# A change to a kernel

A Trainium2 kernel in raw Bass. Each change is traced through the code before it is run; then its result is given, and at the end why.

## The inputs

From the reference program:

~~~python
D_MODEL = 1024
BATCH = 1
SEQ = 256
DEPTH = 1
SC_WIDTH = D_MODEL
CONV_K = 3
GMLP_WIDTH = D_MODEL
GMLP_GROUPS = 8
GMLP_GROUP_DIM = GMLP_WIDTH // GMLP_GROUPS
CHUNK = 128
N_EXPERTS = 32
TOP_K = 4
D_FF = D_MODEL
SWIGLU_LIMIT = 7.0
SWIGLU_ALPHA = 1.702
MOE_BLOCK = 256
NORM_EPS = 1e-6
D_IN = 3 * SC_WIDTH + 2 * GMLP_WIDTH + 2 * D_MODEL
kernel_name = "hybrid_conv_gmlp_moe_adaln_trunk"
_drawn_inputs = setup_inputs
def setup_inputs(seed: int = 0) -> dict:
    key = jax.random.key(seed)
    ks = jax.random.split(key, 19)
    def nrm(k, shape, std):
        return jax.random.normal(k, shape, jnp.float32) * std
    return {
        "x": nrm(ks[0], (BATCH, SEQ, D_MODEL), 1.0),
        "c": nrm(ks[1], (BATCH, D_MODEL), 1.0),
        "w_ada": nrm(ks[2], (DEPTH, D_MODEL, 6 * D_MODEL), 0.5 * D_MODEL ** -0.5),
        "b_ada": nrm(ks[3], (DEPTH, 6 * D_MODEL), 0.1),
        "norm_mix_g": 1.0 + nrm(ks[4], (DEPTH, D_MODEL), 0.05),
        "w_in": nrm(ks[5], (DEPTH, D_MODEL, D_IN), D_MODEL ** -0.5),
        "conv_w": nrm(ks[6], (DEPTH, CONV_K, SC_WIDTH), CONV_K ** -0.5),
        "w_spatial": nrm(ks[7], (DEPTH, GMLP_GROUPS, CHUNK, CHUNK), CHUNK ** -0.5),
        "b_spatial": 1.0 + nrm(ks[8], (DEPTH, GMLP_GROUPS, CHUNK), 0.1),
        "ln_v_g": 1.0 + nrm(ks[9], (DEPTH, GMLP_WIDTH), 0.05),
        "w_out": nrm(ks[10], (DEPTH, D_MODEL, D_MODEL), D_MODEL ** -0.5),
        "norm_ffn_g": 1.0 + nrm(ks[11], (DEPTH, D_MODEL), 0.05),
        "router_w": nrm(ks[12], (DEPTH, D_MODEL, N_EXPERTS), D_MODEL ** -0.5),
        "router_b": nrm(ks[13], (DEPTH, N_EXPERTS), 0.01),
        "w_gate_up": nrm(ks[14], (DEPTH, N_EXPERTS, D_MODEL, 2 * D_FF), D_MODEL ** -0.5),
        "b_gate_up": nrm(ks[15], (DEPTH, N_EXPERTS, 2 * D_FF), 0.02),
        "w_down": nrm(ks[16], (DEPTH, N_EXPERTS, D_FF, D_MODEL), D_FF ** -0.5),
        "b_down": nrm(ks[17], (DEPTH, N_EXPERTS, D_MODEL), 0.02),
        "final_norm_g": 1.0 + nrm(ks[18], (D_MODEL,), 0.05),
    }
def setup_inputs(seed=0):
    import zlib
    import numpy as np
    out = dict(_drawn_inputs(seed))
    spreads = {}
    factors = {'b_spatial': 3.601, 'ln_v_g': 6.097, 'router_b': 11.754, 'b_gate_up': 8.0, 'b_down': 8.0}
    for name, (base, spread) in spreads.items():
        noise = np.random.default_rng([zlib.crc32(name.encode()), seed]).standard_normal(out[name].shape)
        drawn = base * np.exp(spread * noise) if base else spread * noise
        out[name] = __import__('jax').numpy.asarray(drawn.astype(out[name].dtype))
    for name, factor in factors.items():
        out[name] = (out[name] * factor).astype(out[name].dtype)
    return out
~~~

## The kernel

This version passes the check below. Parts that the changes do not touch are left out, as marked.

~~~python
import concourse.bass as bass
from concourse import mybir
from contextlib import ExitStack
def hybrid_trunk(nc, x_in, c_in, w_ada, b_ada, norm_mix_g, w_in, conv_w, w_spatial, b_spatial, ln_v_g,
                 w_out, norm_ffn_g, router_w, router_b, w_gate_up, b_gate_up, w_down, b_down,
                 final_norm_g, out):
    f32r = mybir.dt.float32r
    f32, i32, u32, bf16 = mybir.dt.float32, mybir.dt.int32, mybir.dt.uint32, mybir.dt.bfloat16
    ALU, ACT, AX = mybir.AluOpType, mybir.ActivationFunctionType, mybir.AxisListType
    ds = bass.ds
    P = 128
    DEPTH, D, D_IN = w_in.shape
    T = x_in.shape[1]
    E = router_w.shape[2]
    FF = w_down.shape[2]
    NG = w_spatial.shape[1]
    TOP_K = 4
    LIMIT, ALPHA, EPS = 7.0, 1.702, 1e-6
    TA = T // P
    KT = D // P
    HALF = 512
    NH = D // HALF
    CAP = 32
    MAXR = T // CAP
    NQ = P // CAP
    QC = D // NQ
    KQ = QC // P
    ALL_ROUNDS = T * TOP_K // CAP + E
    QW = HALF // P
    assert DEPTH == 1 and T == 2 * P and D == 2 * HALF and FF == D and NG == KT and E == 32
    SC_X, SC_B, SC_C, U_, V_, GATE_A, GATE_B = range(7)
# ... lines 32 to 39 left out
    PARTS = 2
# ... lines 41 to 66 left out
    with ctx:
        def sb(name, shape, dt=f32):
            return ctx.enter_context(nc.sbuf_tensor(name, shape, dt))
        def sem(name):
            return ctx.enter_context(nc.semaphore(name))
# ... lines 72 to 88 left out
        hT = trio[:, 0, :].rearrange("p (k t) -> p k t", t=T)
        x_sb = trio[:, 2, :].rearrange("p (a n) -> p a n", a=TA)
        HV = sb("HV", [P, TA, D])
        mod = sb("mod", [P, 3, HALF])
        EW = sb("EW", [P, 3 * HALF])
        b_gu = sb("b_gu", [P, HALF])
        ident = sb("ident", [P, P])
        iota = sb("iota", [P, CAP])
        pos = sb("pos", [P, TA, E])
        wts = sb("wts", [P, TA, E])
        cols = sb("cols", [P, 8 * KT])
        stat = sb("stat", [P, 56])
# ... lines 101 to 111 left out
        rw = late[:, 3 * P:3 * P + KT * E].rearrange("p (k e) -> p k e", k=KT)
        cond = late[:, 5 * P:5 * P + KT * 32].rearrange("p (k r) -> p k r", k=KT)
        stack = late[:, 7 * P:7 * P + E]
        rb = late[:, 7 * P + E:7 * P + 2 * E]
        cT = late[:, 7 * P + 2 * E:7 * P + 2 * E + KT]
        shm = late[:, 7 * P + 2 * E + KT:7 * P + 2 * E + 2 * KT]
# ... lines 118 to 120 left out
        junk = [tmp[:, D:2 * D], tmp[:, 2 * D:3 * D]]
        hf = tmp[:, D:3 * D].rearrange("p (k t) -> p k t", t=T)
        rows = EW[0:8 * KT, HALF:HALF + P]
        row_sum = stat[:, 2:3]
# ... lines 125 to 146 stand in the diff
        key, key_turned, ahead, rank_row, hit_id, hit_more = [order_row(i) for i in range(6)]
        id_row, more_row, unit_row, upto, passed, hit_round, round_row = [order_row(6 + i) for i in range(7)]
        rank_col, id_col, more_col, owner, expert_col = [stat[:, 51 + i:52 + i] for i in range(5)]
        rounds = mod[0:1, 1, 0:6 * E + 1].bitcast(i32)
        pcol = stat[:, 50:51]
# ... lines 152 to 157 stand in the diff
        SET_AT = [RING + set_of(len(piece_of) - 4 + i) for i in range(3)]
        PLACE = (R1, R2, R0, "spare", 8, 9, R3, SET_AT[1], SET_AT[2], SET_AT[0], 7, "trio")
        TURN = 2
        TURNS = (E - 2) // TURN
# ... lines 162 to 170 left out
        def gate_up_row(u, k):
# ... lines 172 to 174 left out
        def down_row(u, k):
# ... lines 176 to 181 left out
        S = work[:, 0:256].rearrange("p (a s) -> p a s", a=TA)
        Sw = work[:, 256:512].rearrange("p (a s) -> p a s", a=TA)
        gfq = work[:, 640:640 + QC]
        sel = work[:, 896:896 + P].rearrange("p (j s) -> p j s", j=4)
        hg = work[:, 1024:1024 + QC]
        hTg = work[:, 1280:1280 + QC].rearrange("p (q s) -> p q s", q=KQ)
        actT = work[:, 1536:1536 + QC].rearrange("p (q s) -> p q s", q=KQ)
        wts4 = work[:, 1536:1536 + TA * P].rearrange("p (a n) -> p a n", a=TA)
        SwT = work[:, 1792:1792 + T]
        yw = EW[:, HALF + QC:HALF + 2 * QC]
        gs, sg, ua = EW[:, 0:QC], EW[:, HALF:HALF + QC], EW[:, 2 * HALF:2 * HALF + QC]
        gfin = unit_pair(UNITS * (E - 2) + 2)[:, 0, 0:D]
        B = [ctx.enter_context(nc.psum_tensor(f"B{n}", [P, HALF], f32)) for n in range(8)]
# ... lines 195 to 201 stand in the diff
        s_slot = [sem(f"s_slot{n}") for n in range(RING + 2)]
# ... lines 203 to 219 left out
        hh_ready = sem("hh_ready"); hl_ready = sem("hl_ready")
# ... lines 221 to 231 stand in the diff
        gathered = sem("gathered"); hg_ready = sem("hg_ready"); hTg_done = sem("hTg_done")
        hTg_ready = sem("hTg_ready"); gu_done = sem("gu_done"); gmin_ready = sem("gmin_ready")
# ... lines 234 to 236 left out
        down_done = sem("down_done"); released = sem("released")
# ... lines 238 to 246 left out
        VS, NMU, VSS, VVAR, VSTD, VRST = 10, 14, 16, 18, 20, 22
        SS2, VAR2, STD2, RST2 = 24, 30, 32, 34
        SS3, VAR3, STD3, RST3 = 36, 42, 44, 46
        WARM = 49
        EPS_AT = 48
# ... lines 252 to 302 left out
        def _(sp):
            sp.dma_start(x_sb[:, :, :], x_in[0].rearrange("(a p) n -> p a n", p=P)).then_inc(s_x, 16)
            for n, (kind, s, h) in enumerate(units):
# ... lines 306 to 312 left out
                if kind == "ada" and s == 0:
                    side, kind_of = h // 2, h % 2
                    c0 = D * kind_of + HALF * side
                    src = w_ada[0].rearrange("(k p) n -> p k n", p=P)[:, :, c0:c0 + HALF]
                    dst = raw_slot(n).rearrange("p (k n) -> p k n", k=KT)
                elif kind == "ada":
                    src = ada_v[h, :, :, 4 * HALF * s:4 * HALF * (s + 1)]
                    dst = raw_slot(n).rearrange("p (k n) -> p k n", k=2)
                elif kind == "in" and s == V_:
                    src = in_v[:, 4 * h:4 * h + 4, V_ * D:V_ * D + D]
                    dst = raw_slot(n).rearrange("p (k n) -> p k n", k=4)
                else:
                    c0 = (s * D if kind == "in" else 0) + h * HALF
                    src = (in_v if kind == "in" else out_v)[:, :, c0:c0 + HALF]
                    dst = raw_slot(n).rearrange("p (k n) -> p k n", k=KT)
# ... lines 328 to 341 left out
                if n == unit_no[TABLES_FFN]:
# ... lines 343 to 345 left out
                    sp.dma_start(rw, router_w[0].rearrange("(k p) e -> p k e", p=P)).then_inc(s_rw, 16)
                    sp.dma_start(rb, router_b[0].partition_broadcast(P)).then_inc(s_rw, 16)
                    for g in range(NQ):
                        sp.dma_start(b_gu[E * g:E * g + E, :], bgu_v[g]).then_inc(s_bgu, 16)
# ... lines 350 to 356 stand in the diff
                    sp.dma_start(unit_pair(u).rearrange("p g n -> p (g n)"), gu_v[e, j]).then_inc(s_unit[u % SLOTS], 16)
                elif PLACE[u % SLOTS] == "trio":
                    sp.dma_start(unit_pair(u), dn_v[e, j - NQ]).then_inc(s_unit[u % SLOTS], 16)
                else:
                    sp.dma_start(unit_pair(u).rearrange("p g n -> p (g n)"),
                                 dn_v[e, j - NQ].rearrange("p g n -> p (g n)")).then_inc(s_unit[u % SLOTS], 16)
# ... lines 363 to 378 left out
            load(7, 1)
            sp.wait_ge(mix_part, 2)
            load(8, 1)
# ... lines 382 to 388 stand in the diff
            def expert_in(q):
                return sp.value_load(expert_at[0:1, ds(q, 1)], min_val=0, max_val=E - 1)
            def next_expert(q, u0, last=False):
                before = freed_before(q)
                e = expert_in(q + TURN)
                for j in range(UNITS - 1 if last else UNITS):
# ... lines 395 to 405 stand in the diff
            for g, s_half in enumerate((s_unit[u % SLOTS], s_last)):
                sp.dma_start(unit_pair(u)[:, g, :], dn_v[e, 1, :, g, :]).then_inc(s_half, 16)
            before = freed_before(E - 2)
            sp.wait_ge(released, before + 3)
# ... lines 410 to 416 left out
        def _(pool):
# ... lines 418 to 440 left out
            one(G_.memset(stack, 0.0), None)
            for j in range(4):
# ... lines 443 to 449 stand in the diff
                        allow_small_or_imprecise_dtypes=True), None)
            for q in range(FIXED):
# ... lines 452 to 462 stand in the diff
            pool.nop().then_inc(swT_ready, 1)
        @block.scalar
        def _(act):
            A = nc.scalar.activation
# ... lines 467 to 469 left out
            act.dma_start(rows[5 * KT:7 * KT, :], b_ada[0][0:2 * D].rearrange("(k p) -> k p", p=P)).then_inc(s_rows, 16)
# ... lines 471 to 486 left out
            def tokens_high(k):
                act.wait_ge(xnT_done, 1)
                act.wait_ge(scale_ready, k // 4 + 1)
                A(hh[:, k, :], B[k // 2][:, T * (k % 2):T * (k % 2) + T], ACT.Identity,
                  scale=scm[:, k:k + 1], bias=shm[:, k:k + 1]).then_inc(hh_ready, 1)
# ... lines 492 to 518 left out
            for h in range(NH):
                for n, s in enumerate(SECTIONS):
                    for b in range(2):
# ... lines 522 to 539 left out
                        else:
# ... lines 541 to 546 left out
                            A(sig, bank, ACT.Sigmoid).then_inc(sec_act, 1)
# ... lines 548 to 550 left out
            for h in range(NH):
# ... lines 552 to 577 stand in the diff
            A(wT, B[7][:, 0:T], ACT.Copy).then_inc(wT_ready, 1)
            def one_round(n):
                act.wait_ge(gmin_ready, n + 1)
                A(sg, gs, ACT.Sigmoid, scale=ALPHA).then_inc(sig_ready, 1)
                act.wait_ge(gathered, n + 2)
                A(halves(hg), paired(Db[:, 0:QC]), ACT.Copy).then_inc(hg_ready, 1)
                act.wait_ge(actT_done, n + 1)
                A(actT, Xb[:, 0:QC].rearrange("p (q s) -> p q s", q=KQ), ACT.Copy).then_inc(actT_ready, 1)
                act.wait_ge(swT_done, n + 1)
                A(SwT, Ub[:, 0:T], ACT.Copy).then_inc(swT_ready, 1)
            act.wait_ge(table_ready, 2)
# ... lines 589 to 593 left out
            def square(n):
# ... lines 595 to 597 left out
                A(squares[n], Yb[n // NH][n % NH][:, :], ACT.Square,
                  accum_out=stat[:, SS3 + n:SS3 + n + 1]).then_inc(x3_sq, 1)
            def deviation(a):
                act.wait_ge(x3_var, a + 1)
                A(stat[:, STD3 + a:STD3 + a + 1], stat[:, VAR3 + a:VAR3 + a + 1], ACT.Sqrt, scale=1.0 / D,
                  bias=stat[:, EPS_AT:EPS_AT + 1]).then_inc(x3_std, 1)
# ... lines 604 to 615 left out
        def _(dve):
            V = nc.vector
            steps = [0]
            def step(ins):
                steps[0] += 1
                ins.then_inc(dve_step, 1)
                dve.wait_ge(dve_step, steps[0])
# ... lines 623 to 773 left out
            dve.wait_ge(fhT_done, 1)
            st_ = B[6][:, :].rearrange("p (q j r) -> p j q r", q=QW, j=4)
            V.tensor_copy(shm.rearrange("p (j q) -> p j q", j=NH), st_[:, 2:4, :, 0]).then_inc(fhT_ready, 1)
            dve.wait_ge(s_gffn, 16 * NH)
            dve.wait_ge(mod_ready, 2)
            V.scalar_tensor_tensor(mod[0:64, 2, :], mod[0:64, 2, :], 1.0, gffn, ALU.add, ALU.mult).then_inc(fs_row, 1)
            dve.wait_ge(fs_row, 1)
            for g in range(NQ):
# ... lines 782 to 789 stand in the diff
                dve.wait_ge(mix_done, n + 1)
                dve.wait_ge(gm_sb, 4 * (h + 1))
                step(V.tensor_tensor(HV[:, a, cs], B[n][:, :], gate[h], ALU.mult))
                V.tensor_tensor(x_sb[:, a, cs], x_sb[:, a, cs], HV[:, a, cs], ALU.add).then_inc(x2_ready, 1)
                dve.wait_ge(x2_ready, n + 1)
# ... lines 795 to 839 stand in the diff
            def select(e):
                for a in range(TA):
                    V.tensor_scalar(S[:, a, :].rearrange("p (g s) -> p g s", g=NQ), iota[:, :].unsqueeze(1).broadcast_to([P, NQ, CAP]),
                                    pos[:, a, ds(e, 1)], None, ALU.is_equal).then_inc(s_ready, 1)
            def select_weighted(e):
                for a in range(TA):
                    V.tensor_scalar(Sw[:, a, :].rearrange("p (g s) -> p g s", g=NQ), iota[:, :].unsqueeze(1).broadcast_to([P, NQ, CAP]),
                                    pos[:, a, ds(e, 1)], wts[:, a, ds(e, 1)], ALU.is_equal, ALU.mult).then_inc(sw_ready, 1)
            def select_bias(e):
                V.tensor_copy(sel, ident[:, :].rearrange("p (g e) -> p g e", g=NQ)[:, :, ds(e, 1)].broadcast_to([P, NQ, CAP])).then_inc(sel_ready, 1)
# ... lines 850 to 869 stand in the diff
            step(V.tensor_scalar(ahead, key, key_turned[:, 0:1], 0.0, ALU.is_gt, ALU.add, accum_out=rank_col))
            step(V.transpose(key_turned, rank_at))
            step(V.transpose(rank_row, rank_col.broadcast_to([P, E])))
            step(V.scalar_tensor_tensor(hit_more, rank_row, key_turned[:, 0:1], nover, ALU.is_equal, ALU.mult, accum_out=more_col))
# ... lines 874 to 876 left out
            V.tensor_copy(expert_at, id_row[0:1, :]).then_inc(order_ready, 1)
# ... lines 878 to 890 left out
            def one_round(n):
                e = dve.value_load(expert_of[0:1, ds(n + 1, 1)], min_val=0, max_val=E - 1)
                dve.wait_ge(gathered, n + 1)
                dve.wait_ge(pos_moved, n + 1)
                select(e)
                dve.wait_ge(gu_done, n + 1)
                V.tensor_scalar(halves(gs), paired(GU[:, 0:QC]), LIMIT, None, ALU.min).then_inc(gmin_ready, 1)
                V.tensor_scalar(halves(ua), paired(GU[:, QC:2 * QC]), LIMIT, -LIMIT, ALU.min, ALU.max).then_inc(clip_done, 1)
                dve.wait_ge(sig_ready, n + 1)
                V.tensor_tensor(gs, gs, sg, ALU.mult).then_inc(gs_ready, 1)
                dve.wait_ge(gs_ready, n + 1)
                dve.wait_ge(clip_done, n + 1)
                V.scalar_tensor_tensor(ua, ua, 1.0, gs, ALU.add, ALU.mult).then_inc(act_ready, 1)
                dve.wait_ge(hTg_done, n + 2)
                V.tensor_copy(hTg, G[:, 0:QC].rearrange("p (q s) -> p q s", q=KQ)).then_inc(hTg_ready, 1)
                dve.wait_ge(swT_done, n + 1)
                select_weighted(e)
                select_bias(e)
                dve.wait_ge(sw_ready, TA * n + 2 * TA)
                V.tensor_scalar(pos[:, :, ds(e, 1)], pos[:, :, ds(e, 1)], -float(CAP), None, ALU.add).then_inc(pos_moved, 1)
                dve.wait_ge(down_done, n + 1)
                V.tensor_tensor(yw, Db[:, 0:QC], gfq, ALU.mult).then_inc(yw_ready, 1)
# ... lines 913 to 936 left out
            output(1, 0)
# ... lines 938 to 944 stand in the diff
            def piece_ready(q):
# ... lines 946 to 950 left out
            def keep_warm(n, bank):
                for _ in range(n):
                    TR(bank[:, 0:P], ident[:, :], ident[:, :])
# ... lines 954 to 1087 left out
            def spread(dst, i, j, signal):
                rows_ = slice(32 * j, 32 * j + 32)
                M(dst[:, :], ident[rows_, 32 * j:32 * j + 1].broadcast_to([32, P]), mod[rows_, i, :], start=True, stop=True).then_inc(signal, 1)
            def turn_x(h, a):
                for q in range(QW):
# ... lines 1093 to 1108 stand in the diff
                    for a in range(TA):
                        for k in ks:
# ... lines 1111 to 1116 left out
                        elif a == TA - 1 and ks[0] == 0:
                            t.then_inc(mix_part, 1)
                        if h == NH - 1 and a == 0 and ks[0] == 0:
                            pe.wait_ge(fs_row, 1)
# ... lines 1121 to 1169 stand in the diff
                        t = M(Db[CAP * g:CAP * g + CAP, 0:QC], S[:, a, CAP * g:CAP * g + CAP], HV[:, a, g * QC:(g + 1) * QC],
                              start=(a == 0), stop=(a == TA - 1))
                t.then_inc(gathered, 1)
            def turn(dst, src, signal):
                for q in range(KQ):
                    t = TR(dst[:, P * q:P * q + P], src[:, P * q:P * q + P], ident[:, :])
                t.then_inc(signal, 1)
            def open_sum(a, h):
# ... lines 1178 to 1204 stand in the diff
                    if k % per == 0:
                        pe.wait_ge(s_unit[u % SLOTS], 16 * (USES * turns + unit_uses(u)))
                    if split and k == KT - KQ:
                        pe.wait_ge(s_last, 16)
                    for g in range(NQ):
                        w = rows_of(u, k % per)
                        o = dst[CAP * g:CAP * g + CAP, :]
                        if rows_of is gate_up_row:
                            w = strip(w, g)
                            o = o.rearrange("p (s c q) -> p s c q", s=2, q=KQ)
# ... lines 1215 to 1233 stand in the diff
                            rows_ = slice(CAP * g, CAP * g + CAP)
                            M(Yb[a][h][:, (g % 2) * QC:(g % 2) * QC + QC], SwT[rows_, a * P:(a + 1) * P], yw[rows_, :],
                              start=False, stop=True, skip_group_check=True).then_inc(y_all if last and q == 1 else spread_out, 1)
# ... lines 1237 to 1256 stand in the diff
                turn(G, hg, hTg_done)
                pe.wait_ge(sw_ready, TA * n + TA)
                pe.wait_ge(swT_ready, n + 1)
                for a in range(TA):
# ... lines 1261 to 1285 stand in the diff
def kernel(**inputs):
# ... lines 1287 to 1301 left out
~~~

## The check

Each version is built for the chip and then run in the instruction-level simulator with its race detector on. The run must end, and the outputs must be finite and agree with the reference within bounds. A version can fail by a data race, a semaphore race, a deadlock, NaN or inf, wrong values, a read of memory that it has not written, or a refusal by the build. The simulator fills memory that was never written with NaN and refuses most reads of bytes that still belong to an earlier tile. The race detector takes semaphore waits and drains, with what follows from them, as order. Queue order serves between TensorE's matmuls and transposes, except in the row-tile case below; on another engine it does not order a compute instruction's write after an earlier compute instruction's read, whatever the distance. It also counts as data races, when nothing orders them, two engines on one PSUM bank and 32-partition quadrant, reads included; two matmuls from different row tiles of one tiling mode into one bank and quadrant; and two Pool instructions in which different Q7 cores both read or both write the same 16 partitions, the cores being counted from each operand's start partition. A wait on an engine's compute instruction covers its earlier compute instructions. Most reads of SBUF or PSUM bytes last written under another tensor's name are refused, padding included.

## Change 1, to the kernel above

~~~diff
--- before.py
+++ after.py
@@ -125,22 +125,24 @@
         gffn = EW[0:64, 2 * HALF:3 * HALF]
         gffn_all = EW[:, 2 * HALF:3 * HALF]
         gate = [sig, stmp]
-        b_dn = EW[:, 0:HALF]
-        part = EW[:, 2 * HALF:2 * HALF + T]
+        b_raw, b_dn = EW[:, 0:HALF], mod[:, 2, :]
+        part = EW[:, 2 * HALF:2 * HALF + T + P]
+        sq_junk = EW[:, HALF:2 * HALF]
         wT = EW[:, 2 * HALF + T:2 * HALF + 2 * T]
-        onehot = mod[:, 0, 0:8 * E].rearrange("p (n e) -> p n e", e=E)
-        logits = mod[:, 0, 8 * E:10 * E].rearrange("p (a e) -> p a e", a=TA)
-        mask = mod[:, 0, 10 * E:11 * E].bitcast(bf16).rearrange("p (a e) -> p a e", a=TA)
+        LW = E + 4
+        ABSENT, TAKEN = -3.0e38, -2.0e38
+        zap = mod[:, 0, 0:2 * LW].rearrange("p (a e) -> p a e", a=TA)
+        expd = mod[:, 0, 3 * E:5 * E].rearrange("p (a e) -> p a e", a=TA)
+        logits = mod[:, 0, 8 * E:8 * E + 2 * LW].rearrange("p (a e) -> p a e", a=TA)
+        mask = mod[:, 0, 11 * E:12 * E].bitcast(bf16).rearrange("p (a e) -> p a e", a=TA)
         top = mod[:, 0, 12 * E:12 * E + 16].rearrange("p (a j) -> p a j", a=TA)
-        topi = mod[:, 0, 12 * E + 16:12 * E + 32].bitcast(u32).rearrange("p (a j) -> p a j", a=TA)
-        topf = mod[:, 0, 12 * E + 32:12 * E + 48].rearrange("p (a j) -> p a j", a=TA)
-        topw = mod[:, 0, 12 * E + 48:12 * E + 56].rearrange("p (a j) -> p a j", a=TA)
-        negm = mod[:, 0, 12 * E + 56:12 * E + 58]
-        esum = mod[:, 0, 12 * E + 58:12 * E + 60]
-        shl = mod[:, 0, 12 * E + 64:13 * E + 64]
+        negm = mod[:, 0, 12 * E + 16:12 * E + 18]
+        esum = mod[:, 0, 12 * E + 18:12 * E + 20]
+        shl = mod[:, 0, 13 * E:14 * E]
+        chosen = mod[:, 0, 14 * E:16 * E].rearrange("p (a e) -> p a e", a=TA)
         over = mod[:, 0, 0:E * (MAXR - 1)].rearrange("p (e m) -> p e m", e=E)
         nover = mod[:, 0, E * (MAXR - 1):E * MAXR]
-        FIXED = 2
+        FIXED = 3
         def order_row(i):
             return mod[:, 0, E * i:E * i + E] if i < 7 else mod[:, 0, E * (i + 1):E * (i + 2)]
         handicap, rank_at = mod[:, 1, 7 * E:8 * E], mod[:, 1, 8 * E:9 * E]
@@ -152,6 +154,7 @@
         n_rounds = rounds[:, 0:E]
         freed = rounds[:, E:2 * E]
         total = rounds[:, 2 * E:2 * E + 1]
+        freed_first = rounds[:, 2 * E + 1:2 * E + 2]
         expert_of = rounds[:, 3 * E:3 * E + ALL_ROUNDS + 1]
         expert_at = rounds[:, 5 * E + 1:6 * E + 1]
         UNITS = 6
@@ -195,7 +198,9 @@
         Yb = [B[0:NH], B[NH:2 * NH]]
         GU, Ub, Db, Xb = B[4], B[5], B[6], B[7]
         G = GU[:, 0:QC]
-        ranks = B[4][:, 0:3 * E]
+        ranks = B[7][:, T:T + 3 * E]
+        lg = [B[a][:, 0:E] for a in range(TA)]
+        lg_shift = B[0][:, E:2 * E]
         s_x = sem("s_x"); s_rows = sem("s_rows"); s_bada_rest = sem("s_bada_rest"); s_first = [sem(f"s_first{c}") for c in range(PARTS)]; s_ada_top = sem("s_ada_top"); s_gffn = sem("s_gffn")
         s_ws = sem("s_ws"); s_bs = sem("s_bs"); s_lng = s_rw = sem("s_rw")
         s_bgu = sem("s_bgu"); s_bdn = sem("s_bdn"); s_gfin = sem("s_gfin"); s_out = sem("s_out")
@@ -221,11 +226,11 @@
         mix_done = sem("mix_done"); gm_sb = sem("gm_sb")
         x2_ready = sem("x2_ready"); xs_ready = sem("xs_ready"); x2_sq = sem("x2_sq"); x2_var = sem("x2_var"); x2_std = sem("x2_std")
         fs_row = sem("fs_row"); fs_done = sem("fs_done"); fh_done = sem("fh_done")
-        fhT_done = sem("fhT_done"); fhT_ready = sem("fhT_ready"); shl_done = sem("shl_done"); shl_ready = sem("shl_ready"); h2_ready = sem("h2_ready"); h2T_done = sem("h2T_done"); h2T_act = sem("h2T_act"); h2T_dve = sem("h2T_dve")
+        fhT_done = sem("fhT_done"); fhT_ready = sem("fhT_ready"); h2_ready = sem("h2_ready"); h2T_done = sem("h2T_done"); h2T_act = sem("h2T_act")
         part_done = sem("part_done"); part_ready = sem("part_ready"); lg_done = sem("lg_done")
         top_ready = sem("top_ready"); exp_done = sem("exp_done"); mask_ready = sem("mask_ready")
         wts_ready = sem("wts_ready"); rank_done = sem("rank_done"); wT_done = sem("wT_done")
-        wT_ready = sem("wT_ready"); table_ready = sem("table_ready"); order_ready = sem("order_ready"); list_ready = sem("list_ready"); c_order = sem("c_order"); x_added = sem("x_added"); y_zero = sem("y_zero"); pos_moved = sem("pos_moved"); over_ready = sem("over_ready")
+        wT_ready = sem("wT_ready"); table_ready = sem("table_ready"); order_ready = sem("order_ready"); list_ready = sem("list_ready"); c_order = sem("c_order"); negm_ready = sem("negm_ready"); w4_ready = sem("w4_ready"); first_ready = sem("first_ready"); absent_set = sem("absent_set"); y_zero = sem("y_zero"); pos_moved = sem("pos_moved"); over_ready = sem("over_ready")
         yw_ready = sem("yw_ready"); spread_out = sem("spread_out"); c_eps = sem("c_eps"); gf_used = sem("gf_used")
         s_unit = [sem(f"s_unit{n}") for n in range(SLOTS)]; s_last = sem("s_last")
         s_ready = sem("s_ready"); sw_ready = sem("sw_ready"); sel_ready = sem("sel_ready")
@@ -350,7 +355,7 @@
                     sp.wait_ge(cols_ready, 1)
                     for i in range(TA * NH):
                         h_dn = i % NH
-                        sp.dma_start(b_dn[E * i:E * i + E, :], b_down[0][:, h_dn * HALF:(h_dn + 1) * HALF]).then_inc(s_bdn, 16)
+                        sp.dma_start(b_raw[E * i:E * i + E, :], b_down[0][:, h_dn * HALF:(h_dn + 1) * HALF]).then_inc(s_bdn, 16)
             def load(u, e):
                 j = u % UNITS
                 if j < NQ:
@@ -382,7 +387,7 @@
             sp.wait_ge(mix_done, TA * NH)
             load(9, 1)
             load(10, 1)
-            sp.wait_ge(x_added, 1)
+            sp.wait_ge(spread_out, NQ)
             load(11, 1)
             def freed_before(q):
                 return sp.value_load(freed[0:1, ds(q, 1)], min_val=0, max_val=UNITS * ALL_ROUNDS)
@@ -395,11 +400,15 @@
                     sp.wait_ge(released, before + (j + 1))
                     load(u0 + j, e)
                 return before, e
+            sp.wait_ge(first_ready, 1)
+            before = sp.value_load(freed_first, min_val=0, max_val=UNITS * ALL_ROUNDS)
+            for j in range(UNITS):
+                sp.wait_ge(released, before + (j + 1))
+                load(j, FIXED - 1)
             sp.wait_ge(order_ready, 2)
             with sp.Fori(0, TURNS - 1) as i:
-                for r in range(TURN):
-                    next_expert(TURN * i + r, UNITS * r)
-            next_expert(E - 2 - TURN, 0)
+                for q in range(1, TURN + 1):
+                    next_expert(TURN * i + q, UNITS * (q % TURN))
             before, e = next_expert(E - 1 - TURN, UNITS, last=True)
             u = UNITS * E - 1
             sp.wait_ge(released, before + UNITS)
@@ -443,7 +452,8 @@
                 v = stack[32 * j:32 * j + 32, :]
                 one(G_.affine_select(out=v, in_=v, compare_op=ALU.not_equal, fill=1.0,
                                      base=0, pattern=[[-1, E]], channel_multiplier=1), c_late if j == 3 else None)
-            pool.wait_ge(lg_done, 1)
+            pool.wait_ge(lg_done, TA)
+            pool.wait_ge(x2_sq, TA * NH)
             one(G_.memset(yw, 0.0), y_zero)
             one(G_.memset(SwT, 0.0), y_zero)
             one(G_.iota(handicap, pattern=[[-1, E]], base=0, channel_multiplier=0,
@@ -452,11 +462,12 @@
                 one(G_.memset(handicap[:, q:q + 1], float(E * E * (FIXED - q))), None)
             one(G_.iota(rank_at[:, 0:FIXED], pattern=[[1, FIXED]], base=0, channel_multiplier=0,
                         allow_small_or_imprecise_dtypes=True), None)
-            thirds = rank_at[:, FIXED:E].rearrange("p (g t) -> p t g", t=3)
             few = (E - FIXED) // 3
+            thirds = rank_at[:, FIXED:FIXED + 3 * few].rearrange("p (g t) -> p t g", t=3)
+            over_thirds = rank_at[:, FIXED + 3 * few:E]
             MILD = 2
             for to, n, step, base in ((thirds[:, 0, 0:MILD], MILD, 1, FIXED + few - MILD), (thirds[:, 0, MILD:few], few - MILD, 1, FIXED),
-                                      (thirds[:, 1, :], few, -1, E - 1), (thirds[:, 2, :], few, 1, FIXED + few)):
+                                      (thirds[:, 1, :], few, -1, E - 1), (over_thirds, E - FIXED - 3 * few, 1, FIXED + 2 * few), (thirds[:, 2, :], few, 1, FIXED + few)):
                 one(G_.iota(to, pattern=[[step, n]], base=base, channel_multiplier=0,
                             allow_small_or_imprecise_dtypes=True), c_order if base == FIXED + few else None)
             pool.nop().then_inc(yw_ready, 1)
@@ -552,26 +563,36 @@
                 for q in range(4):
                     A(gate[h][32 * q:32 * q + 32, :], mod[32 * h:32 * h + 32, 1, :], ACT.Copy).then_inc(gm_sb, 1)
             A(stat[:, WARM:WARM + 1], stat[:, VVAR:VVAR + 1], ACT.Sqrt).then_inc(act_step, 1)
+            def turned(h, a):
+                act.wait_ge(h2T_done, TA * h + a + 1)
+                A(hT[:, QW * h:QW * h + QW, a * P:(a + 1) * P], B[TA * h + a][:, :].rearrange("p (k t) -> p k t", t=P), ACT.Copy).then_inc(h2T_act, 1)
             for n in range(TA * NH):
                 act.wait_ge(x2_ready, n + 1)
                 a, h = n % TA, n // TA
-                A(gffn_all, x_sb[:, a, h * HALF:(h + 1) * HALF], ACT.Square,
+                A(sq_junk, x_sb[:, a, h * HALF:(h + 1) * HALF], ACT.Square,
                   accum_out=stat[:, SS2 + 2 * a + h:SS2 + 2 * a + h + 1]).then_inc(x2_sq, 1)
                 act.wait_ge(x2_sq, n + 1)
                 if n == TA - 1:
                     for a2 in range(TA):
-                        act.wait_ge(h2T_done, a2 + 1)
-                        A(hT[:, 0:QW, a2 * P:(a2 + 1) * P], B[a2][:, :].rearrange("p (k t) -> p k t", t=P), ACT.Copy).then_inc(h2T_act, 1)
+                        turned(0, a2)
+                if n == TA:
+                    turned(1, 0)
+            act.wait_ge(part_done, 1)
+            A(part, B[6][:, 0:T + P], ACT.Copy).then_inc(part_ready, 1)
             act.wait_ge(x2_var, 1)
-            A(stat[:, STD2:STD2 + TA], stat[:, VAR2:VAR2 + TA], ACT.Sqrt).then_inc(x2_std, 1)
-            act.wait_ge(h2T_done, 4)
-            A(hT[:, QW:KT, P:T], B[3][:, :].rearrange("p (k t) -> p k t", t=P), ACT.Copy).then_inc(h2T_act, 1)
-            act.wait_ge(part_done, 1)
-            A(part, B[6][:, 0:T], ACT.Copy).then_inc(part_ready, 1)
-            act.wait_ge(top_ready, 1)
+            act.wait_ge(c_eps, 1)
+            A(stat[:, STD2:STD2 + TA], stat[:, VAR2:VAR2 + TA], ACT.Sqrt, scale=1.0 / D,
+              bias=stat[:, EPS_AT:EPS_AT + 1]).then_inc(x2_std, 1)
+            turned(1, 1)
             for a in range(TA):
-                A(topw[:, a, :], top[:, a, 0:TOP_K], ACT.Exp, bias=negm[:, a:a + 1],
-                  accum_out=esum[:, a:a + 1]).then_inc(exp_done, 1)
+                act.wait_ge(top_ready, a + 1)
+                A(negm[:, a:a + 1], top[:, a, 0:1], ACT.Copy, scale=-1.0).then_inc(negm_ready, 1)
+                act.wait_ge(negm_ready, a + 1)
+                A(expd[:, a, :], logits[:, a, 0:E], ACT.Exp, bias=negm[:, a:a + 1]).then_inc(exp_done, 1)
+            act.wait_ge(wts_ready, 1)
+            for a in range(TA):
+                A(wts4[:, a, :].rearrange("p (r e) -> p r e", e=E), chosen[:, a, :].unsqueeze(1).broadcast_to([P, P // E, E]),
+                  ACT.Copy, scale=esum[:, a:a + 1]).then_inc(w4_ready, 1)
             act.wait_ge(gathered, 1)
             A(halves(hg), paired(Db[:, 0:QC]), ACT.Copy).then_inc(hg_ready, 1)
             act.wait_ge(wT_done, 1)
@@ -782,8 +803,11 @@
                 V.tensor_copy(gfq[CAP * g:CAP * g + CAP, :], mod[64 + 32 * (g // 2):96 + 32 * (g // 2), 2, (g % 2) * QC:(g % 2) * QC + QC]).then_inc(gf_used, 1)
             dve.wait_ge(s_bdn, 16 * TA * NH)
             step(V.tensor_copy(gffn_all[0:2 * E, :], mod[2 * E:4 * E, 2, :]))
-            step(V.tensor_tensor(b_dn[0:2 * E, :], b_dn[0:2 * E, :], gffn_all[0:2 * E, :], ALU.mult))
-            V.tensor_tensor(b_dn[2 * E:4 * E, :], b_dn[2 * E:4 * E, :], mod[2 * E:4 * E, 2, :], ALU.mult).then_inc(gf_used, 1)
+            dve.wait_ge(gf_used, NQ)
+            step(V.tensor_tensor(b_dn[2 * E:4 * E, :], b_raw[2 * E:4 * E, :], mod[2 * E:4 * E, 2, :], ALU.mult))
+            dve.wait_ge(fs_done, NH)
+            V.tensor_tensor(b_dn[0:2 * E, :], b_raw[0:2 * E, :], gffn_all[0:2 * E, :], ALU.mult).then_inc(gf_used, 1)
+            V.memset(logits[:, :, E:LW], ABSENT).then_inc(absent_set, 1)
             for n in range(TA * NH):
                 a, h = n % TA, n // TA
                 cs = slice(h * HALF, (h + 1) * HALF)
@@ -795,45 +819,34 @@
                 dve.wait_ge(fs_done, h + 1)
                 V.tensor_tensor(HV[:, a, cs], x_sb[:, a, cs], B[6 + h][:, :], ALU.mult).then_inc(xs_ready, 1)
             dve.wait_ge(x2_sq, TA * NH)
-            step(V.tensor_tensor(stat[:, VAR2:VAR2 + TA], stat[:, SS2:SS2 + 4:2], stat[:, SS2 + 1:SS2 + 4:2], ALU.add))
-            V.tensor_scalar(stat[:, VAR2:VAR2 + TA], stat[:, VAR2:VAR2 + TA], 1.0 / D, EPS, ALU.mult, ALU.add).then_inc(x2_var, 1)
-            dve.wait_ge(h2T_done, 3)
-            V.tensor_copy(hT[:, QW:KT, 0:P], B[2][:, :].rearrange("p (k t) -> p k t", t=P)).then_inc(h2T_dve, 1)
+            V.tensor_tensor(stat[:, VAR2:VAR2 + TA], stat[:, SS2:SS2 + 4:2], stat[:, SS2 + 1:SS2 + 4:2], ALU.add).then_inc(x2_var, 1)
             dve.wait_ge(x2_std, 1)
             step(V.reciprocal(stat[:, RST2:RST2 + TA], stat[:, STD2:STD2 + TA]))
             def h_norm(h, a):
                 cs = slice(h * HALF, (h + 1) * HALF)
                 dve.wait_ge(fh_done, h + 1)
                 V.scalar_tensor_tensor(HV[:, a, cs], HV[:, a, cs], stat[:, RST2 + a:RST2 + a + 1], B[4 + h][:, :], ALU.mult, ALU.add).then_inc(h2_ready, 1)
+            def choose(a):
+                dve.wait_ge(lg_done, a + 1)
+                if a == 0:
+                    step(V.tensor_tensor(shl, lg_shift, rb, ALU.add))
+                step(V.scalar_tensor_tensor(logits[:, a, 0:E], lg[a], stat[:, RST2 + a:RST2 + a + 1], shl, ALU.mult, ALU.add))
+                V.max(top[:, a, :], logits[:, a, 0:E]).then_inc(top_ready, 1)
+                dve.wait_ge(top_ready, a + 1)
+                step(V.memset(top[:, a, TOP_K:8], ABSENT))
+                step(V.match_replace(zap[:, a, :], top[:, a, :], logits[:, a, :], TAKEN))
+                V.tensor_tensor(mask[:, a, :], zap[:, a, 0:E], logits[:, a, 0:E], ALU.not_equal).then_inc(mask_ready, 1)
+            def keep_chosen(a):
+                dve.wait_ge(exp_done, a + 1)
+                dve.wait_ge(mask_ready, a + 1)
+                step(V.scalar_tensor_tensor(chosen[:, a, :], expd[:, a, :], 1.0, mask[:, a, :], ALU.mult, ALU.mult, accum_out=esum[:, a:a + 1]))
             h_norm(0, 0)
+            dve.wait_ge(absent_set, 1)
+            choose(0)
+            choose(1)
             h_norm(0, 1)
             h_norm(1, 0)
-            dve.wait_ge(shl_done, 1)
-            V.tensor_tensor(shl, B[0][:, 0:E], rb, ALU.add).then_inc(shl_ready, 1)
-            dve.wait_ge(shl_ready, 1)
-            dve.wait_ge(lg_done, 1)
-            for a in range(TA):
-                step(V.scalar_tensor_tensor(logits[:, a, :], B[6][:, T + a * E:T + (a + 1) * E], stat[:, RST2 + a:RST2 + a + 1],
-                                            shl, ALU.mult, ALU.add))
-            for a in range(TA):
-                step(V.max(top[:, a, :], logits[:, a, :]))
-            V.tensor_scalar(negm, top[:, :, 0], -1.0, None, ALU.mult).then_inc(top_ready, 1)
-            for a in range(TA):
-                step(V.max_index(topi[:, a, :], top[:, a, :], logits[:, a, :]))
-            step(V.tensor_copy(topf, topi))
-            oh = onehot.rearrange("p (a j) e -> p a j e", a=TA)
-            for a in range(TA):
-                step(V.tensor_tensor(oh[:, a], iota[:, 0:E].unsqueeze(1).broadcast_to([P, TOP_K, E]),
-                                     topf[:, a, 0:TOP_K].unsqueeze(2).broadcast_to([P, TOP_K, E]), ALU.is_equal))
-            for a in range(TA):
-                V.tensor_reduce(mask[:, a, :], oh[:, a].rearrange("p j e -> p e j"), AX.X, ALU.max).then_inc(mask_ready, 1)
-            h_norm(1, 1)
-            dve.wait_ge(exp_done, TA)
             dve.wait_ge(mask_ready, TA)
-            step(V.reciprocal(esum, esum))
-            step(V.tensor_tensor(topw, topw, esum.unsqueeze(2).broadcast_to([P, TA, TOP_K]), ALU.mult))
-            for a in range(TA):
-                step(V.tensor_tensor(oh[:, a], oh[:, a], topw[:, a, :].unsqueeze(2).broadcast_to([P, TOP_K, E]), ALU.mult))
             dve.wait_ge(rank_done, 1)
             step(V.scalar_tensor_tensor(pos[:, :, :], ranks[:, 0:TA * E].rearrange("p (a e) -> p a e", a=TA), 1.0, mask, ALU.add, ALU.mult))
             step(V.tensor_scalar(pos[:, :, :], pos[:, :, :], -1.0, None, ALU.add))
@@ -850,20 +863,24 @@
             dve.wait_ge(c_iota, 1)
             dve.wait_ge(c_ident, 1)
             select(0)
+            h_norm(1, 1)
             for a in range(TA):
-                V.tensor_reduce(wts[:, a, :], oh[:, a].rearrange("p j e -> p e j"), AX.X, ALU.add).then_inc(wts_ready, 1)
-            dve.wait_ge(wts_ready, TA)
-            V.tensor_copy(wts4.rearrange("p a (r e) -> p a r e", e=E), wts[:, :, :].unsqueeze(2).broadcast_to([P, TA, P // E, E])).then_inc(wts_ready, 1)
+                keep_chosen(a)
+            V.reciprocal(esum, esum).then_inc(wts_ready, 1)
+            dve.wait_ge(wts_ready, 1)
             step(V.scalar_tensor_tensor(over, ranks[:, TA * E:TA * E + E].unsqueeze(2).broadcast_to([P, E, MAXR - 1]), 1.0 / CAP,
                                         iota[:, 1:MAXR].unsqueeze(1).broadcast_to([P, E, MAXR - 1]), ALU.mult, ALU.is_gt))
             step(V.tensor_reduce(nover, over, AX.X, ALU.add))
             V.tensor_scalar(n_rounds[:, 0:FIXED], nover[0:1, 0:FIXED], 1.0, None, ALU.add).then_inc(table_ready, 1)
+            V.tensor_scalar(freed_first, nover[0:1, 0:1], float(UNITS), None, ALU.mult).then_inc(first_ready, 1)
+            dve.wait_ge(hTg_done, 1)
+            V.tensor_copy(hTg, G[:, 0:QC].rearrange("p (q s) -> p q s", q=KQ)).then_inc(hTg_ready, 1)
+            select_bias(0)
+            V.tensor_tensor(wts[:, :, :], chosen, esum.unsqueeze(2).broadcast_to([P, TA, E]), ALU.mult).then_inc(wts_ready, 1)
+            dve.wait_ge(wts_ready, 2)
             select_weighted(0)
-            select_bias(0)
             dve.wait_ge(sw_ready, TA)
             V.tensor_scalar(pos[:, :, 0:1], pos[:, :, 0:1], -float(CAP), None, ALU.add).then_inc(pos_moved, 1)
-            dve.wait_ge(hTg_done, 1)
-            V.tensor_copy(hTg, G[:, 0:QC].rearrange("p (q s) -> p q s", q=KQ)).then_inc(hTg_ready, 1)
             dve.wait_ge(c_order, 1)
             step(V.scalar_tensor_tensor(key, nover, float(E), handicap, ALU.mult, ALU.add))
             step(V.transpose(key_turned, key))
@@ -938,7 +955,7 @@
         @block.tensor
         def _(pe):
             M = nc.tensor.matmul
-            WARM_FIRST, WARM_SPLIT, WARM_RANK = 40, 8, 16
+            WARM_FIRST, WARM_SPLIT = 40, 8
             TR = nc.tensor.transpose
             def arrived(n):
                 pe.wait_ge(*landed(n))
@@ -1093,16 +1110,25 @@
                     k = QW * h + q
                     t = TR(B[TA * h + a][:, P * q:P * q + P], HV[:, a, k * P:(k + 1) * P], ident[:, :])
                 t.then_inc(h2T_done, 1)
-            def route(ks):
+            def route_early():
+                for k in range(4):
+                    M(B[6][32 * k:32 * k + 32, 0:T], rw[:, k, :], hT[:, k, :], start=True, stop=True)
+                for k in range(KT):
+                    j = k % 4
+                    t = M(B[6][32 * j:32 * j + 32, T:T + P], rw[:, k, :], shm[:, k:k + 1].broadcast_to([P, P]), start=(k < 4), stop=(k >= 4))
+                t.then_inc(part_done, 1)
+            def route(a, ks):
                 for k in ks:
-                    j = k % 4
-                    t = M(B[6][32 * j:32 * j + 32, 0:T], rw[:, k, :], hT[:, k, :], start=(k < 4), stop=(k >= 4))
+                    t = M(lg[a], hT[:, k, a * P:(a + 1) * P], rw[:, k, :], start=(a == 0 and k == 4), stop=(a == 1 and k == KT - 1))
                 return t
+            def residual(a, h):
+                M(Yb[a][h][:, :], ident[:, :], x_sb[:, a, h * HALF:(h + 1) * HALF],
+                  start=True, stop=True, skip_group_check=True).then_inc(spread_out, 1)
             pe.wait_ge(c_late, 1)
             pe.wait_ge(mod_ready, 1)
             pe.wait_ge(sec_act, act_bank(NH - 1, GATE_A, 1))
             for h in range(NH):
-                for ks in (range(0, 4), range(4, 6), range(6, 8)):
+                for ks in ((range(0, 4), range(4, 6), range(6, 8)) if h == 0 else (range(0, 4), range(4, 8))):
                     q = V_ALL + HALVES + 2 * h + ks[0] // 4
                     piece_ready(q)
                     rows_h, rows_l = [in_set(w, q).rearrange("p (k n) -> p k n", n=HALF) for w in (wh, wl)]
@@ -1121,49 +1147,45 @@
                             pe.wait_ge(fhT_ready, 1)
                             for i in range(NH):
                                 spread(B[6 + i], 2, i, fs_done)
+                        if h == NH - 1 and a == 0 and ks[0] == 4:
+                            pe.wait_ge(xs_ready, TA)
+                            for a2 in range(TA):
+                                turn_x(0, a2)
                     if h == 0 and ks[0] == 0:
                         pe.wait_ge(sec_act, act_bank(NH - 1, GATE_B, 1))
                         pe.wait_ge(sp_used, NG // 2)
                         for q in range(QW):
                             t = TR(B[6][:, P * q:P * q + P], mod[:, 1, P * q:P * q + P], ident[:, :])
                         t.then_inc(fhT_done, 1)
-                    if h == NH - 1 and ks[0] == 4:
-                        pe.wait_ge(xs_ready, TA)
-                        for a in range(TA):
-                            turn_x(0, a)
                 if h == 0:
                     for i in range(NH):
                         spread(B[4 + i], 1, 2 + i, fh_done)
-            pe.wait_ge(h2T_act, 2)
+            pe.wait_ge(xs_ready, TA + 1)
+            turn_x(1, 0)
+            pe.wait_ge(h2T_act, TA)
             pe.wait_ge(s_rw, 32)
-            route(range(0, 4))
-            for k in range(KT):
-                t = M(B[0][:, 0:E], shm[:, k:k + 1].broadcast_to([P, P]), rw[:, k, :], start=(k == 0), stop=(k == KT - 1))
-            t.then_inc(shl_done, 1)
-            for a in range(TA):
-                pe.wait_ge(xs_ready, TA + a + 1)
-                turn_x(1, a)
-            pe.wait_ge(h2T_dve, 1)
-            pe.wait_ge(h2T_act, 3)
-            route(range(4, 8)).then_inc(part_done, 1)
-            keep_warm(5, B[1])
+            route_early()
+            pe.wait_ge(h2T_act, TA + 1)
+            route(0, (4, 5))
+            pe.wait_ge(xs_ready, TA + 2)
+            turn_x(1, 1)
+            route(0, (6, 7))
             pe.wait_ge(part_ready, 1)
-            for a in range(TA):
-                t = M(B[6][:, T + a * E:T + (a + 1) * E], part[:, a * P:(a + 1) * P], stack, start=True, stop=True)
-            t.then_inc(lg_done, 1)
-            pe.wait_ge(shl_ready, 1)
-            for a in range(TA):
-                for h in range(NH):
-                    t = M(Yb[a][h][:, :], ident[:, :], x_sb[:, a, h * HALF:(h + 1) * HALF],
-                          start=True, stop=True, skip_group_check=True)
-            t.then_inc(x_added, 1)
+            M(lg[0], part[:, 0:P], stack, start=False, stop=True)
+            M(lg_shift, part[:, T:T + P], stack, start=True, stop=True).then_inc(lg_done, 1)
+            M(lg[1], part[:, P:T], stack, start=True, stop=False)
+            pe.wait_ge(h2T_act, TA + 2)
+            route(1, range(4, 8)).then_inc(lg_done, 1)
+            residual(1, 0)
             pe.wait_ge(mask_ready, TA)
-            pe.wait_ge(h2_ready, TA)
             M(ranks[:, 0:E], below, mask[:, 0, :], start=True, stop=True)
             M(ranks[:, E:2 * E], below, mask[:, 1, :], start=True, stop=False)
             M(ranks[:, E:2 * E], ones, mask[:, 0, :], start=False, stop=True)
             M(ranks[:, 2 * E:3 * E], ones, mask[:, 0, :], start=True, stop=False)
             M(ranks[:, 2 * E:3 * E], ones, mask[:, 1, :], start=False, stop=True).then_inc(rank_done, 1)
+            residual(1, 1)
+            residual(0, 0)
+            residual(0, 1)
             def gather():
                 for a in range(TA):
                     for g in range(NQ):
@@ -1178,27 +1200,21 @@
                 rows_ = slice(E * (NH * a + h), E * (NH * a + h) + E)
                 M(Yb[a][h][:, :], wT[rows_, a * P:(a + 1) * P], b_dn[rows_, :],
                   start=False, stop=True, skip_group_check=True).then_inc(spread_out, 1)
-            keep_warm(WARM_RANK, B[7])
             pe.wait_ge(s_ready, TA)
             pe.wait_ge(h2_ready, TA * NH)
             gather()
-            pe.wait_ge(wts_ready, TA + 1)
+            pe.wait_ge(hg_ready, 1)
+            turn(G, hg, hTg_done)
+            pe.wait_ge(w4_ready, TA)
+            pe.wait_ge(table_ready, 1)
             for a in range(TA):
                 t = TR(B[7][:, a * P:(a + 1) * P], wts4[:, a, :], ident[:, :])
             t.then_inc(wT_done, 1)
-            pe.wait_ge(hg_ready, 1)
-            pe.wait_ge(table_ready, 1)
-            turn(G, hg, hTg_done)
-            pe.wait_ge(wT_ready, 1)
-            pe.wait_ge(gf_used, NQ + 1)
-            for a in range(TA):
-                for h in range(NH):
-                    open_sum(a, h)
             pe.wait_ge(y_zero, 2)
             pe.wait_ge(s_bgu, 16 * NQ)
             rnd = pe.alloc_register("pe_round")
             pe.reg_mov(rnd, 0)
-            def stream(dst, src, rows_of, u0, turns, first, split=False):
+            def stream(dst, src, rows_of, u0, turns, split=False, after_first=None):
                 per = KQ if rows_of is gate_up_row else 2 * KQ
                 for k in range(KT):
                     u = u0 + k // per
@@ -1215,19 +1231,21 @@
                         else:
                             w = w[:, g * QC:(g + 1) * QC]
                         t = M(o, src[:, k % KQ, CAP * (k // KQ):CAP * (k // KQ) + CAP], w,
-                              start=(first and k == 0), stop=(k == KT - 1))
+                              start=(k == 0), stop=(k == KT - 1))
                     if k % per == per - 1 and k < KT - 1:
                         t.then_inc(released, 1)
+                    if k == per - 1 and after_first is not None:
+                        after_first()
                 return t
             def bias():
                 pairs = b_gu[:, :].rearrange("p (c j q) -> p c j q", j=2, q=KQ)
                 for g in range(NQ):
                     for s in range(2):
                         M(GU[CAP * g:CAP * g + CAP, s * QC:(s + 1) * QC].rearrange("p (c q) -> p c q", q=KQ),
-                          sel[:, NH * s + g // 2, :], pairs[:, :, g % 2, :], start=(s == 0), stop=False)
-            def scatter(n, last=False):
+                          sel[:, NH * s + g // 2, :], pairs[:, :, g % 2, :], start=False, stop=False)
+            def scatter(n, biased, last=False):
                 for q in range(2):
-                    pe.wait_ge(spread_out, 2 * NQ * n + NQ * (q + 1))
+                    pe.wait_ge(spread_out, 2 * NQ * n + NQ * (q + 1 + biased))
                     for a in range(TA):
                         for h in range(NH):
                             g = 2 * h + (q + a) % 2
@@ -1237,20 +1255,21 @@
             def wait_outputs(n):
                 pe.wait_ge(yw_ready, n + 1)
                 pe.wait_ge(swT_ready, n + 1)
-            def one_round(r, turns, split):
+            def one_round(r, turns, biased, split):
                 n = pe.snap(rnd, min_val=0, max_val=ALL_ROUNDS)
                 u0 = UNITS * r
-                pe.wait_ge(sel_ready, n + 1)
                 pe.wait_ge(hTg_ready, n + 1)
-                bias()
-                stream(GU, hTg, gate_up_row, u0, turns, False).then_inc(gu_done, 1)
+                def bias_now():
+                    pe.wait_ge(sel_ready, n + 1)
+                    bias()
+                stream(GU, hTg, gate_up_row, u0, turns, after_first=bias_now).then_inc(gu_done, 1)
                 pe.wait_ge(yw_ready, n + 1)
                 pe.wait_ge(s_ready, TA * n + 2 * TA)
                 gather()
                 pe.wait_ge(gu_done, n + 1)
                 pe.nop().then_inc(released, 1)
                 wait_outputs(n)
-                scatter(n)
+                scatter(n, biased)
                 pe.wait_ge(act_ready, n + 1)
                 turn(Xb, ua, actT_done)
                 pe.wait_ge(hg_ready, n + 2)
@@ -1261,25 +1280,32 @@
                     t = TR(Ub[:, a * P:(a + 1) * P], Sw[:, a, :], ident[:, :])
                 t.then_inc(swT_done, 1)
                 pe.wait_ge(actT_ready, n + 1)
-                stream(Db[:, 0:QC], actT, down_row, u0 + NQ, turns, True, split).then_inc(down_done, 1)
+                stream(Db[:, 0:QC], actT, down_row, u0 + NQ, turns, split).then_inc(down_done, 1)
                 pe.wait_ge(down_done, n + 1)
                 pe.nop().then_inc(released, 1)
                 pe.reg_add(rnd, rnd, 1)
-            def expert(e, r, turns, split=False):
+            def expert(e, r, turns, biased=0, split=False):
                 more = pe.value_load(n_rounds[0:1, ds(e, 1)], min_val=1, max_val=MAXR)
                 with pe.Fori(0, more):
-                    one_round(r, turns, split)
+                    one_round(r, turns, biased, split)
             with nc.Fori(0, TURNS, engines=[pe.engine], hint_back_edge=True) as i:
                 for r in range(TURN):
                     expert(TURN * i + r, r, i)
                 pe.wait_ge(order_ready, 3)
-            expert(E - 2, 0, TURNS)
-            expert(E - 1, 1, TURNS, split=True)
+            pe.wait_ge(wT_ready, 1)
+            pe.wait_ge(gf_used, NQ + 1)
+            n = pe.snap(rnd, min_val=0, max_val=ALL_ROUNDS)
+            pe.wait_ge(spread_out, 2 * NQ * n + NQ)
+            for a in range(TA):
+                for h in range(NH):
+                    open_sum(a, h)
+            expert(E - 2, 0, TURNS, biased=1)
+            expert(E - 1, 1, TURNS, biased=1, split=True)
             n = pe.snap(rnd, min_val=0, max_val=ALL_ROUNDS)
             pe.wait_ge(swT_ready, n + 1)
             pe.wait_ge(hTg_ready, n + 1)
             wait_outputs(n)
-            scatter(n, last=True)
+            scatter(n, 1, last=True)
 _INS = ["x", "c", "w_ada", "b_ada", "norm_mix_g", "w_in", "conv_w", "w_spatial", "b_spatial", "ln_v_g",
         "w_out", "norm_ffn_g", "router_w", "router_b", "w_gate_up", "b_gate_up", "w_down", "b_down",
         "final_norm_g"]
~~~

### Trace

1. Hunks in order.
- Views: `b_raw` = EW[:, 0:512], `b_dn` moves to mod[:, 2, :], `part` grows to EW 1024:1408, `sq_junk` = EW 512:1024; new `zap`, `expd`, `chosen`, padded `logits` in mod[:, 0]; FIXED 3.
- `freed_first` = rounds[65].
- `ranks` moves to B[7][:, 256:352]; `lg[a]` = B[a][:, 0:32]; `lg_shift` = B[0][:, 32:64].
- Semaphores: adds negm_ready, w4_ready, first_ready, absent_set; drops shl_done, shl_ready, h2T_dve, x_added.
- SP: b_down lands in `b_raw`; load(11) waits spread_out 4; expert 2 loaded separately; loop shifted by one.
- Pool: waits lg_done 2 and x2_sq 4; rank_at iotas reshaped.
- ACT: all four `turned` copies, part copy, Sqrt with scale and bias, negm, Exp, wts4.
- DVE: b_dn product, `choose`, `keep_chosen`, reordered table work.
- PE: `route_early`, `route(a, ks)`, `residual`, bias after the first unit, open_sum moved behind the loop.

2. Layout in mod[:, 0]: zap 0:72, expd 96:160, logits 256:328, mask 352:384, top 384:400, negm 400:402, esum 402:404, shl 416:448, chosen 448:512. These are disjoint. `over` (0:224) reuses zap and expd only after the stepped `keep_chosen` reads, which waited exp_done. `hit_round` (384:416), which overlaps esum, is written after `dve.wait_ge(c_order, 1)`; ACT reads esum for wts4. The order exists through the hTg path only if ACT's wts4 precedes it: DVE waits hTg_done 1, PE waited hg_ready 1, and ACT's hg copy follows the wts4 copies. A wait on an engine's compute instruction covers its earlier compute instructions, so this closes.

3. The `b_dn` product. It overwrites mod[64:128, 2] after `dve.wait_ge(gf_used, NQ)` covers the gfq reads and the stepped gffn_all copy. It overwrites mod[0:64, 2] after `dve.wait_ge(fs_done, NH)` covers both spreads. Both inputs start in the same quadrant (64 with 64, 0 with 0). This wait now stands before DVE's mix loop. PE issues the spreads at h=1, a=0, ks 0, needing only fs_row and fhT_ready, both raised earlier, so no cycle forms in the printed lines.

4. `sq_junk` overlaps `sig`/`stmp` possibly; their definitions are left out. `part` overwrites gffn_all: the last DVE read precedes xs_ready, PE waits xs_ready 3, then part_done. Ordered.

5. `route_early` in B[6], quadrant j. First loop: start=True on columns 0:256. Second loop k=0..3: start=True on columns 256:384 clears the bank's bits in quadrant j, data kept. k=4..7 accumulate on 256:384, whose bits were just set. Columns 0:256 are finished. B[6] was read by DVE for n=0,1 (`B[6 + h]`, h=0), covered by xs_ready 2. Correct. ACT's copy of B[6] meets no other engine there: DVE at n=2,3 reads B[7].

6. The flags on lg[0] in B[0]. `route(0, (4, 5))`: k=4 has `start=(a == 0 and k == 4)` True, k=5..7 accumulate. `M(lg[0], part[:, 0:P], stack, start=False, stop=True)` adds the early part. `M(lg_shift, ..., start=True)` then clears the bits, but lg[0] is complete. B[0] was last read by turned(0,0), covered by `h2T_act, TA`.

7. The flags on lg[1] in B[1]. `M(lg[1], part[:, P:T], stack, start=True, stop=False)` opens the group; `route(1, range(4, 8))` has start False for a=1 and accumulates after `pe.wait_ge(h2T_act, TA + 2)`. Sum correct. During this DVE's choose(0) reads B[0], and ACT's turned(1,1) reads B[3]. Different banks.

8. Can ACT, PE and DVE wait in a cycle? ACT at n=2 waits h2T_done 3 (PE turn_x(1,0), needs xs_ready 3). ACT n=3 squares, waits part_done (PE route_early, needs h2T_act 2), then x2_var (DVE after x2_sq 4), Sqrt, then turned(1,1) needs h2T_done 4 (PE needs h2T_act 3, xs_ready 4). All are met. turn_x(1,1) writes B[3], read by DVE at n=3 before xs_ready 4; turn_x(1,0) writes B[2] after xs_ready 3. No cycle.

9. `residual`. residual(1,0) writes Yb[1][0] = B[2], last read by turned(1,0), covered by h2T_act 4. residual(1,1) writes B[3], same cover. residual(0,0) writes B[0] and residual(0,1) writes B[1], read by DVE in choose(0) and choose(1); `pe.wait_ge(mask_ready, TA)` precedes them and covers those reads. spread_out reaches 4, matching the earlier four open_sum increments; scatter with biased=0 waits 8n+4 and 8n+8; after the loop four open_sum increments add 4, matched by `biased`. open_sum waits 8n+4, all increments so far.

10. `ranks` in B[7]. PE writes after mask_ready 2, which covers DVE's reads of B[7] at n=2,3. The transposes of wts4 into B[7][:, 0:256] share the bank with DVE's reads of ranks; the last read is the `over` step, before table_ready 1, and PE waits `table_ready, 1`. Closed.

11. The removed wait `pe.wait_ge(h2_ready, TA)` guarded B[4] for ranks. `turn(G, hg, ...)` into B[4] now follows `h2_ready, TA * NH`. h_norm(1,1) waits only fh_done, so gather proceeds.

12. wts4 shares work[1536:1792] with actT. ACT writes wts4, PE reads it after w4_ready 2, ACT waits wT_done before later rounds. ACT reads esum after `wts_ready, 1`; DVE raises wts_ready to 1, waits, later to 2, both from one engine. `wT` (EW 1280:1536) overlaps `part` (to 1408), whose PE reads precede wT_done. wT must now survive until after the loop: `ua` is EW 1024:1280, `yw` 768:1024, `gs` 0:256, `sg` 512:768. None reaches 1280. `b_dn` in mod[:, 2] survives, which is why it left EW. Pool's yw memset over sq_junk waits x2_sq 4.

13. `choose`. `V.max` writes top; ACT reads `top[:, a, 0:1]` after top_ready while DVE memsets `top[:, a, 4:8]`: disjoint bytes. match_replace with four real values and four ABSENT values against four ABSENT pads yields a mask of four. `zap` overwrites mod[:, 0, 0:72], formerly onehot. Does ACT's Exp see logits written? top_ready a+1 follows the stepped write. In the printed lines the pad memset into mod[:, 0, 288:292] happens earlier than any former write there; earlier readers of mod[:, 0] are left out. Copy with an AP scale (`scale=esum[...]`) on ACT: the Trainium skill does not say whether the build accepts it.

14. k=0 start=True per quadrant g over the 512 columns; bias follows with start=False after k=1 and accumulates; later k accumulate. Is GU free at k=0? The removed early `sel_ready, n+1` wait goes, but `hTg_ready, n + 1` covers DVE's read of G and its earlier gs/ua reads.

15. SP. `freed_first` = nover[0]*6, so waits are before+1..6, matching freed_before(0)=6*(rounds-1). Loop i=0..13 gives q=1..28 with slots 6,0; then q=29 at slot 6. Experts 3..31 load. rank_at: few=9, thirds 3:30, over_thirds ranks 21,22; thirds cover 10,11, 3..9, 31..23, 12..20: a permutation. The c_order iota (base 12) is last; base 10, 3, 31, 21 differ. rounds[65] lies between total and expert_of (96).

16. Weighing. No printed line shows a fault. The riskiest new access is the wts4 transpose into B[7] beside DVE's ranks reads, closed by `pe.wait_ge(table_ready, 1)`. Remaining risk lies in unseen readers of sq_junk and mod[:, 0] and in the build's view of the ACT Copy. The forecast is a pass.

Verdict before the run: it passes the check (chance of passing: 62 in 100).

### Result

The version passed the check. It also gave the right result on a Trainium2 chip.

## Why change 1 passed

A near version failed with a data race:

~~~text
PsumBankConflict: PSUM bank conflict (core 0): Activation READ(B6) and the earlier PE WRITE(B6) both use PSUM bank 6, partitions 0-31, and nothing orders them: the earlier instruction is PE instruction #1523 and engine Activation is only synchronized with PE instructions through #1521.
Prior Instruction I-3079 :  PE Matmult out=[dt.float32@B6_set+384:[[512, 128], [1, 32]]] in=[dt.float32@tmp_set+6688:[[8192, 128], [1, 32]], dt.float32@trio_set+1280:[[6144, 128], [1, 128]]] start_tensor_calc=False stop_tensor_calc=False tile_size=(128, 128) tile_position=(0, 0) 
[cut]
~~~

From that version to this one (the hunks that bear on the fault; 2 others are left out):

~~~diff
--- before.py
+++ after.py
@@ -200,6 +200,6 @@
         G = GU[:, 0:QC]
         ranks = B[7][:, T:T + 3 * E]
-        lg = B[6][:, T + P:T + P + 2 * E].rearrange("p (a e) -> p a e", a=TA)
-        lg_shift = B[6][:, T + P + 2 * E:T + P + 3 * E]
+        lg = [B[a][:, 0:E] for a in range(TA)]
+        lg_shift = B[0][:, E:2 * E]
         s_x = sem("s_x"); s_rows = sem("s_rows"); s_bada_rest = sem("s_bada_rest"); s_first = [sem(f"s_first{c}") for c in range(PARTS)]; s_ada_top = sem("s_ada_top"); s_gffn = sem("s_gffn")
         s_ws = sem("s_ws"); s_bs = sem("s_bs"); s_lng = s_rw = sem("s_rw")
@@ -832,5 +831,5 @@
                 if a == 0:
                     step(V.tensor_tensor(shl, lg_shift, rb, ALU.add))
-                step(V.scalar_tensor_tensor(logits[:, a, 0:E], lg[:, a, :], stat[:, RST2 + a:RST2 + a + 1], shl, ALU.mult, ALU.add))
+                step(V.scalar_tensor_tensor(logits[:, a, 0:E], lg[a], stat[:, RST2 + a:RST2 + a + 1], shl, ALU.mult, ALU.add))
                 V.max(top[:, a, :], logits[:, a, 0:E]).then_inc(top_ready, 1)
                 dve.wait_ge(top_ready, a + 1)
@@ -1119,7 +1118,7 @@
                     t = M(B[6][32 * j:32 * j + 32, T:T + P], rw[:, k, :], shm[:, k:k + 1].broadcast_to([P, P]), start=(k < 4), stop=(k >= 4))
                 t.then_inc(part_done, 1)
-            def route(a, ks, first=False):
+            def route(a, ks):
                 for k in ks:
-                    t = M(lg[:, a, :], hT[:, k, a * P:(a + 1) * P], rw[:, k, :], start=(first and k == ks[0]), stop=(not first and k == KT - 1))
+                    t = M(lg[a], hT[:, k, a * P:(a + 1) * P], rw[:, k, :], start=(a == 0 and k == 4), stop=(a == 1 and k == KT - 1))
                 return t
             def residual(a, h):
@@ -1168,15 +1167,15 @@
             route_early()
             pe.wait_ge(h2T_act, TA + 1)
-            route(0, (4, 5), first=True)
+            route(0, (4, 5))
             pe.wait_ge(xs_ready, TA + 2)
             turn_x(1, 1)
             route(0, (6, 7))
             pe.wait_ge(part_ready, 1)
-            M(lg[:, 0, :], part[:, 0:P], stack, start=False, stop=True)
+            M(lg[0], part[:, 0:P], stack, start=False, stop=True)
             M(lg_shift, part[:, T:T + P], stack, start=True, stop=True).then_inc(lg_done, 1)
-            M(lg[:, 1, :], part[:, P:T], stack, start=True, stop=False)
+            M(lg[1], part[:, P:T], stack, start=True, stop=False)
             pe.wait_ge(h2T_act, TA + 2)
             route(1, range(4, 8)).then_inc(lg_done, 1)
-            residual(0, 0)
+            residual(1, 0)
             pe.wait_ge(mask_ready, TA)
             M(ranks[:, 0:E], below, mask[:, 0, :], start=True, stop=True)
@@ -1185,7 +1184,7 @@
             M(ranks[:, 2 * E:3 * E], ones, mask[:, 0, :], start=True, stop=False)
             M(ranks[:, 2 * E:3 * E], ones, mask[:, 1, :], start=False, stop=True).then_inc(rank_done, 1)
+            residual(1, 1)
+            residual(0, 0)
             residual(0, 1)
-            residual(1, 0)
-            residual(1, 1)
             def gather():
                 for a in range(TA):
~~~

The weak place is B[6] between `route_early()` and ACT's `A(part, B[6][:, 0:T + P], ACT.Copy)`. That copy waits only on `part_done`, raised by the last matmul of `route_early`. TensorE goes on to `route(0, (4, 5))` after only `pe.wait_ge(h2T_act, TA + 1)`, which ACT's `turned(1, 0)` raises before that copy, and reaches `pe.wait_ge(part_ready, 1)` only after `route(0, (6, 7))`. The deciding rule, from the Trainium skill page "PSUM — Partial Sum Buffer" and from the check, is that two engines may not use one bank and 32-partition quadrant unordered, even at disjoint columns.

In the near version `lg` began at column `T + P` = 384 of B[6]. The message names a PE write at `B6_set+384`, 32 columns, start and stop both False, two instructions past ACT's synchronised point (#1523 against #1521). That fits k=5 of `route(0, (4, 5), first=True)`. ACT's read is likely the part copy of columns 0:384. Message and page agree.

`lg = [B[a][:, 0:E] for a in range(TA)]` and `lg_shift = B[0][:, E:2 * E]` take those matmuls out of B[6]. B[0] and B[1] were last read by ACT's `turned(0, a2)`, covered by `pe.wait_ge(h2T_act, TA)`. The move needs its companion: `residual(0, 0)` and `residual(0, 1)` overwrite those banks and stand after `pe.wait_ge(mask_ready, TA)`; breaking that order is not run. The kernel before the change kept its logits in B[6], protected by `pe.wait_ge(part_ready, 1)`.

The trace in hindsight. Steps 5 to 7 and 9 decided it: the logits sit in B[0] and B[1], free after `h2T_act, TA`, so ACT's part copy has B[6] alone. Step 5 tested that copy against DVE and left TensorE's next writes unnamed. Step 16 ranked the wts4 transpose riskiest; the near run failed at B[6].

Step 13 is incomplete: the memset over `logits[:, :, E:LW]` covers 288:292 and also 324:328, which the step does not name. The earlier kernel's printed writes there (`logits` 256:320, `mask` 320:352) came after the mix loop, so "earlier than any former write there" holds for the printed lines.

Steps 4 and 13 rested on left-out lines (`sig`, `stmp`, earlier users of mod[:, 0]). The pass settles those for the check, and the build accepted the Copy with `scale=esum[:, a:a + 1]`.

To carry over. When matmuls are moved ahead of the wait that signals a PSUM bank has been copied out, check which bank each of them writes: the ACT or DVE read of that bank and quadrant must be ordered against them even at disjoint columns. When an accumulator moves to another bank, check that bank's last reader and its next writer.
